# Two transformer layers with differential and top-k attention, gating and per-layer embeddings

A Trainium2 kernel in raw Bass, and a series of changes to it. Each change is traced through the code, then its result is given.

The kernel runs two layers over 256 tokens, held as two blocks of 128 rows in `resid`. SP streams 108 weight units, and each is split into `w_hi` and `w_lo`, so that the tensor engine sums three products per piece into the four `proj` banks of PSUM. `layer_steps` builds one list of steps per layer, in which attention steps from `PLACE` are slotted behind numbered weight pieces, and the tensor, scalar and vector engines walk that list in order. Counting semaphores order the engines: `wait_bank` holds the tensor engine until the previous reader of a bank is done, `unit_used` recycles weight slots, and `at_hi` and `at_lo` publish transposed activations. The `last` steps of the final layer work on the second 512 columns of block 1 in two halves of 256 before SP stores them.

## The inputs

The reference program's inputs, by name, type and shape:

~~~text
x: float32 [1, 256, 1024]
p: float32 [2, 1, 256, 256]
pre_norm_g: float32 [2, 1024]
w_in: float32 [2, 1024, 4420]
w_out: float32 [2, 1024, 1024]
post_norm_g: float32 [2, 1024]
lambda_q1: float32 [2, 64]
lambda_k1: float32 [2, 64]
lambda_q2: float32 [2, 64]
lambda_k2: float32 [2, 64]
subln_g: float32 [2, 128]
w_ple_gate: float32 [2, 1024, 1024]
w_ple_proj: float32 [2, 256, 1024]
ple_norm_g: float32 [2, 1024]
~~~

## The kernel

This version passes the check below. Parts that the changes do not touch are left out, as marked.

~~~python
import math
from contextlib import ExitStack
import concourse.bass as bass
from concourse import mybir
DEPTH, SEQ, D_MODEL, D_PLE = 2, 256, 1024, 256
P = 128
NB = SEQ // P
KT = D_MODEL // P
HEAD = 64
CHUNK = 64
TOPK = min(256, SEQ // 4)
D_HALF = D_MODEL // 2
A_HEADS, B_HEADS, IDX_HEADS = 8, 4, 4
ROT = HEAD // 4
EPS = 1e-6
NEG = -1e30
INADMISSIBLE = -1e38
TAKEN = -3e38
IDX_W = IDX_HEADS * HEAD + HEAD + IDX_HEADS
N = 512
_sizes = [D_HALF, D_HALF, D_HALF, IDX_HEADS * HEAD, HEAD, IDX_HEADS, D_HALF, D_HALF, D_HALF, D_HALF, D_HALF]
_off = [sum(_sizes[:i]) for i in range(len(_sizes))]
COL = dict(QA=_off[0], KA=_off[1], VA=_off[2], IDX=_off[3], GA=_off[6], QB=_off[7], KB=_off[8], VB=_off[9],
           GB=_off[10])
KU = 2
IN_CHUNKS = ["IDX", "QB", "KB", "VB", "QA", "KA", "VA", "GB", "GA"]
UNITS = [("PLE", n, 0, KU, N) for n in range(2)]
for _c in IN_CHUNKS:
    UNITS += [(_c, 0, k, KU, IDX_W if _c == "IDX" else N) for k in range(0, KT, KU)]
WO_K = [4, 6, 0, 2]
for _c in ("WO", "WG"):
    UNITS += [(_c, n, k, KU, N) for n in range(2) for k in (WO_K if _c == "WO" else range(0, KT, KU))]
U = len(UNITS)
FIRST = {}
for _i, _u in enumerate(UNITS):
    FIRST.setdefault(_u[0], _i)
FIRST_OF = {}
for _i, _u in enumerate(UNITS):
    FIRST_OF.setdefault((_u[0], _u[1]), _i)
LAST_OF = {(_u[0], _u[1]): _i for _i, _u in enumerate(UNITS)}
UQ = KT // KU
B0_ORDER = [("PLE", 0), ("PLE", 1)] + [(c, 0) for c in IN_CHUNKS] + [("WO", 0), ("WO", 1), ("WG", 0), ("WG", 1)]
RAW_SLOTS, SLOTS = 5, 10
LENT = range(RAW_SLOTS, RAW_SLOTS + 6)
START = 10
HOLD = 2
LEAD, PACE = 8, 1.75
WARM = 4
UE = KU * N
PLACE = dict(
    lam=15,
    QB=[5, 3],
    KB=[9, 12],
    QA=[25, 29],
    KA=[32, 37],
    S=[12, 15, 18, 34, 42, 44],
    E=[13, 16, 24, 36, 43, 44],
    R=[16, 16, 19, 19, 24, 24, 40, 43, 44, 44, 44, 45],
    PT=[19, 23, 26, 40, 41, 45, 46, 50, 51],
    PV=[20, 25, 28, 42, 52, 52],
    glu=46,
    hv=[21, 27],
    hn=[23, 29],
    topk=[[0, 0, 2, 6, 6, 7, 10, 11], [12, 24, 24, 25, 26, 26, 27, 31]],
    y=[51, 52, 53])
S_WITH = {1: 2, 4: 5}
def layer_steps(L):
    out = []
    def mms(chunk, order, side):
        for i, (u, b) in enumerate(order):
            out.append(("mm", FIRST[chunk] + u, b))
            out.extend(side.get(i, ()))
    both = [(u, b) for u in range(UQ) for b in range(NB)]
    one = lambda b, n=UQ: [(u, b) for u in range(n)]
    ple = [(n, b) for n in range(2) for b in range(NB)]
    t8 = lambda src, b: [("t8", src, b, 0), ("t8", src, b, 1)]
    y8 = lambda b, half: [("t8", "y", b, half)]
    if L == 0:
        i0 = FIRST["IDX"]
# ... lines 80 to 93 left out
    else:
        out += [("ple0", 1, 1, L - 1)]
        mms("PLE", ple, {0: t8("h", 0) + [("psq", 1, 1, L - 1), ("ple1", 1, L - 1)], 2: [("pre", 1, L)]})
        mms("IDX", one(0), {})
        mms("QB", one(0), {1: t8("h", 1), 3: [("TI", 0)]})
        mms("IDX", one(1), {})
        mms("QB", one(1), {2: [("TI", 1)], 3: [("D",)]})
    mid = [[] for _ in range(7 * len(both))]
    placed = [(PLACE["lam"], ("lam",)), (PLACE["glu"], ("glu", 0))]
    for kind in ("S", "E", "R", "PT", "PV"):
        placed += [(i, (kind, n)) for n, i in enumerate(PLACE[kind])]
    for kind in ("hv", "hn"):
        placed += [(i, (kind, b)) for b, i in enumerate(PLACE[kind])]
    for chunk in ("QB", "KB", "QA", "KA"):
        placed += [(i, ("T", chunk, b)) for b, i in enumerate(PLACE[chunk])]
    for b in range(NB):
        placed += [(i, ("topk", b, r)) for r, i in enumerate(PLACE["topk"][b])]
    placed += [(PLACE["y"][0], ("t8", "y", 0, 1)), (PLACE["y"][1], ("t8", "y", 0, 0)), (PLACE["y"][2], ("ylo", 0))]
    rank = {"glu": 0, "PV": 1, "PT": 2, "T": 3, "S": 4, "E": 5, "hv": 6, "hn": 7, "R": 8, "topk": 9,
            "lam": 10, "t8": 11, "ylo": 12}
    for i, step in sorted(placed, key=lambda q: (q[0], 4.5 if q[1] == ("PV", 3) else rank[q[1][0]], q[1][1:])):
        mid[i].append(step)
    for c, chunk in enumerate(["KB", "VB", "QA", "KA", "VA", "GB"]):
        mms(chunk, one(0) + one(1), dict(enumerate(mid[c * len(both):(c + 1) * len(both)])))
    mms("GA", one(0) + one(1), dict(enumerate(mid[6 * len(both):])))
    mixed = [(u, 0) for u in (0, 1, 2, 3, 4)] + [(u, 1) for u in (0, 1)] + [(u, 0) for u in (5, 6, 7)] \
        + [(u, 1) for u in (2, 3, 4, 5, 6, 7)]
    mms("WO", mixed, {0: y8(1, 1), 3: y8(1, 0), 4: [("ylo", 1), ("post0", 0, 0)], 10: [("post0", 0, 1)], 11: [("post1", 0), ("post0", 1, 0)],
                      14: t8("x", 0) + ([("pT", L + 1)] if L + 1 < DEPTH else [])})
    mms("WG", mixed, {0: [("post0", 1, 1)], 1: [("post1", 1)], 3: t8("x", 1), 4: [("ple0", 0, 0, L), ("psq", 0, 0, L)],
                      10: [("ple0", 0, 1, L), ("psq", 0, 1, L)], 11: [("ple1", 0, L), ("ple0", 1, 0, L)],
                      12: ([("pre", 0, L + 1)] if L + 1 < DEPTH else []) + [("psq", 1, 0, L)]})
    if L + 1 == DEPTH:
        out += [("last", 0), ("last", 1), ("last", 2)]
    return out
def all_steps():
    steps = [(L, s) for L in range(DEPTH) for s in layer_steps(L)]
    pieces = [pos for pos, (L, s) in enumerate(steps) if s[0] == "mm"]
    first_use, last_use = {}, {}
# ... lines 133 to 157 left out
def build(nc, x, p, pre_norm_g, w_in, w_out, post_norm_g, lambda_q1, lambda_k1, lambda_q2, lambda_k2, subln_g,
          w_ple_gate, w_ple_proj, ple_norm_g, rope, out):
    fp32, f32r, bf16 = mybir.dt.float32, mybir.dt.float32r, mybir.dt.bfloat16
    ALU, ACT, AX = mybir.AluOpType, mybir.ActivationFunctionType, mybir.AxisListType
    STEPS, HIGH, LOW = all_steps()
    ctx = ExitStack()
    with ctx:
        def sb(name, shape, dt=fp32):
            return ctx.enter_context(nc.sbuf_tensor(name, shape, dt))
        def sem(name):
            return ctx.enter_context(nc.semaphore(name))
# ... lines 169 to 223 left out
        proj = [ctx.enter_context(nc.psum_tensor(f"proj{i}", [P, N], fp32)) for i in range(4)]
        sc = [ctx.enter_context(nc.psum_tensor(f"sc{i}", [P, N], fp32)) for i in range(2)]
        tr = ctx.enter_context(nc.psum_tensor("tr", [P, N], fp32))
        pv = ctx.enter_context(nc.psum_tensor("pv", [P, N], fp32))
# ... lines 228 to 244 left out
        t8_done, at_hi, at_lo = sem("t8_done"), sem("at_hi"), sem("at_lo")
        ptr_done, p_hi_done, p_lo_done = sem("ptr_done"), sem("p_hi_done"), sem("p_lo_done")
        ple_out = sem("ple_out")
        idx_out, z_out, v_out = sem("idx_out"), sem("z_out"), sem("v_out")
        rope_idx, rope_z = sem("rope_idx"), sem("rope_z")
        tr_done, tr_out = sem("tr_done"), sem("tr_out")
        qk_hi_done = sem("qk_hi_done")
        dots_done, relu_done, score_done = sem("dots_done"), sem("relu_done"), sem("score_done")
        mask_done = sem("mask_done")
        s_done, max_done, exp_done, mix_done = (sem(n) for n in ("s_done", "max_done", "exp_done", "mix_done"))
        rec_done = sem("rec_done")
        pv_done, pv_out = sem("pv_done"), sem("pv_out")
        sqh_done, varh_done, rstdh_done = sem("sqh_done"), sem("varh_done"), sem("rstdh_done")
        sig_done, glu_done, y_done = sem("sig_done"), sem("glu_done"), sem("y_done")
        gate_done, ya_done = sem("gate_done"), sem("ya_done")
        wo_scaled, wg_sig, e_done = sem("wo_scaled"), sem("wg_sig"), sem("e_done")
        lam_sum, lam_exp, lam_done = sem("lam_sum"), sem("lam_exp"), sem("lam_done")
        dve_chain, pool_chain = sem("dve_chain"), sem("pool_chain")
        eg_done, stored = sem("eg_done"), sem("stored")
        lent = {g: t for g, t in zip(LENT, [g_ple[:, :], e_g[1], e_g[0],
                                            probs[:, 0:2, :].rearrange("p a n -> p (a n)"),
                                            probs[:, 2:4, :].rearrange("p a n -> p (a n)"), g_norm[:, :]])}
        def raw_turn(g):
            return divmod(g if g < RAW_SLOTS else g - len(LENT), RAW_SLOTS)
        def landing(g, width):
            return (lent[g] if g in LENT else raw[:, raw_turn(g)[1], :])[:, 0:width]
        def landed(g):
            turn, slot = raw_turn(g)
            return (first_in[g - RAW_SLOTS], 16) if g in LENT else (raw_in[slot], 16 * (turn + 1))
        def h_index(L, b, half):
            return 2 * b + half + 1 if L == 0 else 2 * L + 2 + b + 1
        def bank_of(chunk, n, b, L=1):
            if chunk == "PLE":
                return 2 * (n if L == 0 else 1 - n) + b
            if chunk in ("WO", "WG"):
                return (2 if b == 0 else 0) + n
            return 2 + b if chunk == "QB" else b
        def wait_sum(eng, L, chunk, n, b):
            if b == 0:
                eng.wait_ge(b0_done, L * len(B0_ORDER) + B0_ORDER.index((chunk, n)) + 1)
            else:
                eng.wait_ge(unit_used, L * U + LAST_OF[chunk, n] + 1)
        Z_ORDER = ["QB", "KB", "QA", "KA"]
        def z_view(chunk, b):
            half = Z_ORDER.index(chunk) % 2
            return work[:, b, half * N:(half + 1) * N]
        tr_steps = [s for s in layer_steps(0) if s[0] in ("TI", "T", "PT")]
        TRN = len(tr_steps)
        QK_WHOLE = [("QB", 0), ("QA", 0)]
        QK_SPLIT = [s[1:] for s in tr_steps if s[0] == "T" and s[1:] not in QK_WHOLE]
        def tr_index(L, s):
            return L * TRN + tr_steps.index(s) + 1
        def s_task(i):
            g, r = divmod(i, 6)
            if r < 2:
                return g, 0, list(range(r, 8, 2)), P
            q, odd = divmod(r - 2, 2)
            return g, 1, [4 * q + odd, 4 * q + odd + 2], SEQ
        def pt_task(n):
            if n < 3:
                si = [0, 2, 4][n]
                _, b, maps, keys = s_task(si)
                return 0, b, [(m // 2, kt, si, j * keys + kt * P)
                              for j, m in enumerate(maps) for kt in range(b + 1)]
            if n < 5:
                return 1, 0, [(h, 0, 6 + h % 2, h // 2 * P) for h in range(4 * (n - 3), 4 * (n - 2))]
            q, j = divmod(n - 5, 2)
            return 1, 1, [(4 * q + 2 * j + odd, kt, 8 + 2 * q + odd, j * SEQ + kt * P)
                          for kt in range(2) for odd in range(2)]
        PT_OF_S = {}
# ... lines 315 to 317 left out
        PV_TASKS = [[0], [1], [2], [3, 4], [5, 6], [7, 8]]
        PV_OF_PT = {n: m for m, members in enumerate(PV_TASKS) for n in members}
        PV_GROUP = [(0, 0, [0]), (0, 1, [1, 2]), (1, 0, [3]), (1, 1, [4, 5])]
        def s_bank(i):
            return proj[2 + i % 2] if i // 2 in S_WITH.values() else sc[i % 2]
        def pt_slot(n):
            return kT[:, :, :] if n == 8 else pT[:, n % 3, :, :]
        T8_BASE = dict(h=0, y=4, x=8)
        def t8_index(kind, b, half):
            return T8_BASE[kind] + 2 * b + (1 - half if kind == "y" else half)
        NQ = N // 2
        tail_ssq = ssq[:, 1, 1, :]
        def tail_cols(q, tile):
            return tile[:, 1, N + q * NQ:N + (q + 1) * NQ]
        def dots_of(b, odd):
            return [tr, pv][odd][:, 0:2 * P] if b == 0 else sc[odd][:, :]
        block = ctx.enter_context(nc.Block())
        @block.sync
        def _(sp):
            def load_x(b):
                sp.dma_start(resid[:, b, :], x[0, b * P:(b + 1) * P, :]).then_inc(x_in[b], 16)
            sp.dma_start(p_raw[:, :, :], p[0, 0].rearrange("(b p) d -> p b d", p=P)).then_inc(p_in[0], 16)
            for g in range(DEPTH * U):
                L, u = divmod(g, U)
                chunk, n, k0, nk, cols = UNITS[u]
                if chunk == "PLE":
                    src = w_ple_proj[L, :, n * N:(n + 1) * N]
                elif chunk == "WO":
                    src = w_out[L, k0 * P:(k0 + nk) * P, n * N:(n + 1) * N]
                elif chunk == "WG":
                    src = w_ple_gate[L, k0 * P:(k0 + nk) * P, n * N:(n + 1) * N]
                else:
                    src = w_in[L, k0 * P:(k0 + nk) * P, COL[chunk]:COL[chunk] + cols]
                if g > LENT[-1]:
                    sp.wait_ge(lo_done, g - RAW_SLOTS + 1 if raw_turn(g)[0] > 1 else raw_turn(g)[1] + 1)
                sp.dma_start(landing(g, nk * cols).rearrange("p (k n) -> p k n", k=nk),
                             src.rearrange("(k p) n -> p k n", p=P)).then_inc(landed(g)[0], 16)
                if g == 1:
                    load_x(0)
                    load_x(1)
                elif g == 5:
                    sp.dma_start(rot_tab[:, :, :], rope.rearrange("(b p) r -> p b r", p=P)).then_inc(rope_in, 16)
            for i in range(2 * NB):
                b, n = divmod(i, 2)
                sp.wait_ge(x2_done, (DEPTH - 1) * 4 + i + 1)
                sp.dma_start(out[0, b * P:(b + 1) * P, n * N:(n + 1) * N], resid[:, b, n * N:(n + 1) * N])\
                    .then_inc(stored, 16)
            sp.wait_ge(stored, 16 * 2 * NB)
        @block.gpsimd
        def _(pool):
            chain = [0]
            def link(ins):
                chain[0] += 1
                ins.then_inc(pool_chain, 1)
                pool.wait_ge(pool_chain, chain[0])
            def bcast(vec):
                return vec.partition_broadcast(P)
            def load_p(L):
                pool.dma_start(p_raw[:, :, :], p[L, 0].rearrange("(b p) d -> p b d", p=P)).then_inc(p_in[L], 16)
            def load_small(L):
                for i, v in enumerate((lambda_q1, lambda_q2, lambda_k1, lambda_k2)):
                    pool.dma_start(lam_in[:, i, :], bcast(v[L, :])).then_inc(small_in, 16)
                pool.dma_start(g_sub[:, :], bcast(subln_g[L, :])).then_inc(small_in, 16)
# ... lines 381 to 392 left out
                def table(t, cols):
                    return t[:, b:b + 1, cols].to_broadcast([P, heads, cols.stop - cols.start])
# ... lines 395 to 401 left out
            def inv_sqrt(i, L, b):
                pool.wait_ge(var_done[i], L * 2 + b + 1)
                nc.gpsimd.tensor_tensor(rstd[:, i, b:b + 1], var[:, i, b:b + 1], minus_half[:, 0:1],
                                        ALU.pow).then_inc(rstd_done[i], 1)
# ... lines 406 to 457 left out
        def _(act):
            def copy(dst, src, scale=1.0):
                return nc.scalar.activation(dst, src, ACT.Copy, scale=scale)
            def square_resid(L, b):
                nc.scalar.activation(work[:, b, :], resid[:, b, :], ACT.Square, scale=D_MODEL ** -0.5,
                                     accum_out=ssq[:, 0, b, 0:1]).then_inc(sq_done[0], 1)
            def emb_copy(L, n, b):
                wait_sum(act, L, "PLE", n, b)
                if L > 0:
                    act.wait_ge(e_done, (L - 1) * 4 + 2 * b + n + 1)
                copy(emb[:, b, n * N:(n + 1) * N], proj[bank_of("PLE", n, b, L)][:, :]).then_inc(ple_out, 1)
            def gate_sigmoid(L, chunk, b):
                if chunk == "GA":
                    act.wait_ge(y_done, L * 2 + b + 1)
                elif L > 0:
                    act.wait_ge(t8_done, (L - 1) * 12 + t8_index("y", b, 0) + 1)
                nc.scalar.activation(gate[:, b, :], proj[bank_of(chunk, 0, b)][:, :], ACT.Sigmoid).then_inc(sig_done, 1)
            act.dma_start(g8[:, :], pre_norm_g[0, :].rearrange("(k p) -> k p", p=P)).then_inc(g8_in, 16)
            act.wait_ge(const_done, 2)
            copy(lam_e[:, :], minus_half[:, 0:2])
            for pos, (L, s) in enumerate(STEPS):
                for g in HIGH[pos]:
                    nk, cols = UNITS[g % U][3:]
                    act.wait_ge(*landed(g))
                    if g == 0:
                        copy(w_hi[:, 0, 0:N], landing(0, N)).then_inc(half_hi, 1)
                        copy(w_hi[:, 0, N:UE], landing(0, UE)[:, N:UE]).then_inc(hi_done, 1)
                        continue
                    if g >= SLOTS:
                        act.wait_ge(unit_used, g - SLOTS + 1)
                    copy(w_hi[:, g % SLOTS, 0:nk * cols], landing(g, nk * cols)).then_inc(hi_done, 1)
                kind = s[0]
                if kind == "mm":
# ... lines 491 to 516 left out
                elif kind == "pT":
                    m = s[1]
                    act.wait_ge(ptr_done, m + 1)
                    copy(p_hi[:, :, :, :].rearrange("p b k t -> p (b k t)"), (pv if m else sc[1])[:, :])\
                        .then_inc(p_hi_done, 1)
                elif kind == "emb":
                    emb_copy(L, s[1], s[2])
# ... lines 524 to 530 left out
                elif kind == "ta":
                    b, half = s[1:]
                    act.wait_ge(t8_done, t8_index("h", b, half) + 1)
                    copy(act_hi[:, b, 4 * half:4 * half + 4, :].rearrange("p k t -> p (k t)"), sc[half][:, :])\
                        .then_inc(at_hi, 1)
                elif kind == "t8":
                    i = t8_index(s[1], s[2], s[3])
                    if s[1] == "y" and s[3] == 0:
                        act.wait_ge(ya_done, L * 2 + s[2] + 1)
                        copy(act_hi[:, s[2], 0:4, :], y_mix[1][s[2]]).then_inc(at_hi, 1)
                        continue
                    act.wait_ge(t8_done, L * 12 + i + 1)
                    copy(act_hi[:, s[2], 4 * s[3]:4 * s[3] + 4, :].rearrange("p k t -> p (k t)"),
                         sc[i % 2][:, :]).then_inc(at_hi, 1)
                elif kind == "TI":
                    b = s[1]
# ... lines 547 to 577 left out
                elif kind == "PT":
                    n = s[1]
                    act.wait_ge(tr_done, tr_index(L, s))
                    if 3 <= n < 8:
                        act.wait_ge(pv_done, L * 6 + PV_OF_PT[n - 3] + 1)
                    copy(pt_slot(n).rearrange("p t q -> p (t q)"), tr[:, :]).then_inc(tr_out, 1)
                elif kind == "PV":
                    for g, b, members in PV_GROUP:
# ... lines 586 to 596 left out
                elif kind == "post0":
                    b, n = s[1:]
                    wait_sum(act, L, "WO", n, b)
                    if b == 1:
                        act.wait_ge(sq_done[1], L * 4 + n + 1)
                    nc.scalar.activation(gate[:, n, :], proj[bank_of("WO", n, b)][:, :], ACT.Square,
                                         scale=D_MODEL ** -0.5, accum_out=ssq[:, 1, b, n:n + 1]).then_inc(sq_done[1], 1)
                elif kind == "ple0":
                    b, n, M = s[1:]
                    wait_sum(act, M, "WG", n, b)
                    half = work[:, b, n * N:(n + 1) * N]
                    nc.scalar.activation(half, proj[bank_of("WG", n, b)][:, :], ACT.Sigmoid).then_inc(wg_sig, 1)
                elif kind == "psq":
                    b, n, M = s[1:]
                    half = work[:, b, n * N:(n + 1) * N]
                    act.wait_ge(e_done, M * 4 + 2 * b + n + 1)
                    if 2 * b + n:
                        act.wait_ge(sq_done[2], M * 4 + 2 * b + n)
                    nc.scalar.activation(gate[:, 1, :], half, ACT.Square, scale=D_MODEL ** -0.5,
                                         accum_out=ssq[:, 2, b, n:n + 1]).then_inc(sq_done[2], 1)
                elif kind == "last" and s[1] == 0:
                    wait_sum(act, L, "WG", 1, 1)
                    for q in range(2):
                        nc.scalar.activation(tail_cols(q, work), proj[bank_of("WG", 1, 1)][:, q * NQ:(q + 1) * NQ],
                                             ACT.Sigmoid).then_inc(wg_sig, 1)
                elif kind == "last" and s[1] == 1:
                    act.wait_ge(sq_done[2], L * 4 + 3)
                    for q in range(2):
                        act.wait_ge(e_done, L * 4 + 4 + q)
                        nc.scalar.activation(gate[:, 1, q * NQ:(q + 1) * NQ], tail_cols(q, work), ACT.Square,
                                             scale=D_MODEL ** -0.5, accum_out=tail_ssq[:, q:q + 1])\
                            .then_inc(sq_done[2], 1)
                elif kind == "lam":
                    act.wait_ge(lam_sum, L + 1)
                    nc.scalar.activation(lam_e[:, :], lam_s[:, :], ACT.Exp).then_inc(lam_exp, 1)
        @block.vector
        def _(dve):
            chain = [0]
            def link(ins):
                chain[0] += 1
                ins.then_inc(dve_chain, 1)
                dve.wait_ge(dve_chain, chain[0])
            def lambda_of(L):
                lam_init = 0.8 - 0.6 * math.exp(-0.3 * L)
                dve.wait_ge(small_in, 16 * 5 * (L + 1))
                link(nc.vector.tensor_tensor(lam_in[:, 0:2, :], lam_in[:, 0:2, :], lam_in[:, 2:4, :], ALU.mult))
                nc.vector.tensor_reduce(lam_s[:, :], lam_in[:, 0:2, :], AX.X, ALU.add).then_inc(lam_sum, 1)
                nc.vector.tensor_scalar(g_sub[:, :], g_sub[:, :], 1.0 - lam_init, None, ALU.mult)
                dve.wait_ge(lam_exp, L + 1)
                nc.vector.tensor_scalar(neg_lam[:, :], lam_e[:, 1:2], lam_e[:, 0:1], -lam_init, ALU.subtract, ALU.add)\
                    .then_inc(lam_done, 1)
            def add_eps(i, L, b, parts):
                dve.wait_ge(sq_done[i], parts * (L * 2 + b + 1))
                if parts == 2:
                    nc.vector.tensor_scalar(var[:, i, b:b + 1], ssq[:, i, b, 0:1], ssq[:, i, b, 1:2], EPS, ALU.add,
                                            ALU.add).then_inc(var_done[i], 1)
                else:
                    nc.vector.tensor_scalar(var[:, i, b:b + 1], ssq[:, i, b, 0:1], EPS, None, ALU.add)\
                        .then_inc(var_done[i], 1)
            for pos, (L, s) in enumerate(STEPS):
# ... lines 657 to 663 left out
                if kind in ("mm", "glu"):
# ... lines 665 to 671 left out
                    nc.vector.tensor_tensor(gate[:, b, :], proj[bank_of(chunk, n, b)][:, :], gate[:, b, :], ALU.mult)\
                        .then_inc(glu_done, 1)
                    dve.wait_ge(glu_done, i)
                    if g == 0:
                        dve.wait_ge(pv_out, L * 4 + b + 1)
# ... lines 677 to 685 left out
                elif kind == "plo" or kind == "pT" and s[1] > 0:
                    m = s[1] if kind == "pT" else 0
                    dve.wait_ge(p_hi_done, m + 1)
                    nc.vector.tensor_tensor(p_lo[:, :, :, :].rearrange("p b k t -> p (b k t)"),
                                            (pv if m else sc[1])[:, :],
# ... lines 691 to 711 left out
                elif kind == "tl":
                    b, half = s[1:]
                    dve.wait_ge(at_hi, t8_index("h", b, half) + 1)
                    cols = act_hi[:, b, 4 * half:4 * half + 4, :].rearrange("p k t -> p (k t)")
                    nc.vector.tensor_tensor(act_lo[:, b, 4 * half:4 * half + 4, :].rearrange("p k t -> p (k t)"),
                                            sc[half][:, :], cols.bitcast(fp32), ALU.subtract).then_inc(at_lo, 1)
                elif kind == "t8":
                    i = t8_index(s[1], s[2], s[3])
                    if s[1] == "y" and s[3] == 0:
# ... lines 721 to 726 left out
                        continue
                    dve.wait_ge(at_hi, L * 12 + i + 1)
                    nc.vector.tensor_tensor(act_lo[:, s[2], 4 * s[3]:4 * s[3] + 4, :].rearrange("p k t -> p (k t)"),
                                            sc[i % 2][:, :],
                                            act_hi[:, s[2], 4 * s[3]:4 * s[3] + 4, :].rearrange("p k t -> p (k t)")
                                            .bitcast(fp32), ALU.subtract).then_inc(at_lo, 1)
                elif kind == "ylo":
                    b = s[1]
                    dve.wait_ge(at_hi, L * 12 + t8_index("y", b, 0) + 1)
                    nc.vector.tensor_tensor(act_lo[:, b, 0:4, :], y_mix[1][b], act_hi[:, b, 0:4, :].bitcast(fp32),
                                            ALU.subtract).then_inc(at_lo, 1)
# ... lines 738 to 853 left out
                elif kind == "ple0":
                    b, n, M = s[1:]
                    half = work[:, b, n * N:(n + 1) * N]
                    dve.wait_ge(wg_sig, M * 4 + 2 * b + n + 1)
                    nc.vector.tensor_tensor(half, half, emb[:, b, n * N:(n + 1) * N], ALU.mult).then_inc(e_done, 1)
                    dve.wait_ge(e_done, M * 4 + 2 * b + n + 1)
# ... lines 860 to 862 left out
                elif kind == "last" and s[1] == 0:
                    dve.wait_ge(sq_done[2], L * 4 + 3)
                    nc.vector.tensor_scalar(var[:, 1, 1:2], ssq[:, 2, 1, 0:1], EPS, None, ALU.add)
                    for q in range(2):
                        dve.wait_ge(wg_sig, L * 4 + 4 + q)
                        nc.vector.tensor_tensor(tail_cols(q, work), tail_cols(q, work), tail_cols(q, emb), ALU.mult)\
                            .then_inc(e_done, 1)
                elif kind == "last":
# ... lines 871 to 873 left out
                    nc.vector.tensor_tensor(e_g[1][:, N + q * NQ:N + (q + 1) * NQ], tail_cols(q, work),
                                            g_ple[:, N + q * NQ:N + (q + 1) * NQ], ALU.mult).then_inc(eg_done, 1)
                    if q == 0:
                        dve.wait_ge(sq_done[2], L * 4 + 5)
# ... lines 878 to 886 left out
                elif kind == "ple1":
# ... lines 888 to 890 left out
                    for n in range(2):
                        cols = slice(n * N, (n + 1) * N)
                        nc.vector.scalar_tensor_tensor(resid[:, b, cols], e_g[b][:, cols], rstd[:, 2, b:b + 1],
                                                       resid[:, b, cols], ALU.mult, ALU.add).then_inc(x2_done, 1)
        @block.tensor
        def _(pe):
            def wait_bank(L, chunk, n, b):
                prev = L - 1
                if chunk == "PLE":
                    if L > 0:
                        pe.wait_ge(wg_sig, prev * 4 + (1 if n == 0 else 3) + b)
                elif chunk == "IDX":
                    pe.wait_ge(ple_out, L * 4 + (2 if L else 0) + b + 1)
                elif chunk == "QB":
                    pe.wait_ge(ple_out, L * 4 + (0 if L else 2) + b + 1)
                elif chunk == "KB":
                    pe.wait_ge(idx_out, L * 2 + b + 1)
                elif chunk == "VB":
                    pe.wait_ge(z_out, L * 8 + 2 + b + 1)
                elif chunk == "QA":
                    pe.wait_ge(v_out, L * 4 + b + 1)
                elif chunk == "KA":
                    pe.wait_ge(z_out, L * 8 + 4 + b + 1)
                elif chunk == "VA":
                    pe.wait_ge(z_out, L * 8 + 6 + b + 1)
                elif chunk == "GB":
                    pe.wait_ge(v_out, L * 4 + 2 + b + 1)
                elif chunk == "GA":
                    pe.wait_ge(glu_done, L * 4 + b + 1)
                elif chunk == "WO" and b == 0:
                    pe.wait_ge(max_done, L * 12 + 12)
                elif chunk == "WO":
                    pe.wait_ge(glu_done, L * 4 + 2 + n + 1)
                else:
                    pe.wait_ge(wo_scaled, L * 4 + 2 * b + n + 1)
            def wait_tr(L, s):
                i = tr_index(L, s)
                if i > 1:
                    pe.wait_ge(tr_out, i - 1)
            def opening_bank(u, b):
                chunk, n, k0, nk, cols = UNITS[u]
                return proj[bank_of(chunk, n, b, 0)][:, 0:cols]
            def high_part(u, b):
                chunk, n, k0, nk, cols = UNITS[u]
                pe.wait_ge(hi_done, u + 1)
                if chunk == "PLE":
                    pe.wait_ge(p_hi_done, 1)
                else:
                    pe.wait_ge(at_hi, t8_index("h", b, k0 // 4) + 1)
                for k in range(nk):
                    nc.tensor.matmul(opening_bank(u, b), (p_hi if chunk == "PLE" else act_hi)[:, b, k0 + k, :],
                                     w_hi[:, u, k * cols:(k + 1) * cols], start=(u == FIRST_OF[chunk, n] and k == 0),
                                     stop=False)
            def rest_part(u, b):
                chunk, n, k0, nk, cols = UNITS[u]
                if chunk == "PLE":
                    pe.wait_ge(p_lo_done, 1)
                else:
                    pe.wait_ge(at_lo, t8_index("h", b, k0 // 4) + 1)
                for k in range(nk):
                    nc.tensor.matmul(opening_bank(u, b), (p_lo if chunk == "PLE" else act_lo)[:, b, k0 + k, :],
                                     w_hi[:, u, k * cols:(k + 1) * cols], start=False, stop=False)
            def logits(L, n, g, b, keys):
                for j in range(N // keys):
                    for part in range(1 if b == 0 else 3):
                        for odd in range(2):
                            m = s_task(2 * n + odd)[2][j]
                            rows = slice(odd * HEAD, (odd + 1) * HEAD)
                            if b == 0:
                                q, k = qT[g][rows, m // 2, 0:P], kT[rows, m // 2, :]
# ... lines 961 to 966 left out
                            if end and j == N // keys - 1:
                                ins.then_inc(s_done, 1)
            def low_part(u, b, src_hi):
                chunk, n, k0, nk, cols = UNITS[u]
                ps = proj[bank_of(chunk, n, b, 0)][:, 0:cols]
                pe.wait_ge(lo_done, u + 1)
                for k in range(nk):
                    last = nc.tensor.matmul(ps, src_hi[:, b, k0 + k, :], w_lo[:, u, k * cols:(k + 1) * cols],
                                            start=False, stop=(u == LAST_OF[chunk, n] and k == nk - 1))
                return last
# ... lines 977 to 979 left out
            for pos, (L, s) in enumerate(STEPS):
                kind = s[0]
                if kind == "mm":
# ... lines 983 to 985 left out
                    ps = proj[bank_of(chunk, n, b, L)][:, 0:cols]
                    first_u = u == FIRST_OF[chunk, n]
                    if L == 0 and chunk in ("PLE", "IDX"):
                        last = low_part(u, b, p_hi if chunk == "PLE" else act_hi)
                        if b == 1:
                            last.then_inc(unit_used, 1)
                        elif u == LAST_OF[chunk, n]:
                            last.then_inc(b0_done, 1)
                        continue
                    if first_u:
                        wait_bank(L, chunk, n, b)
                    pe.wait_ge(lo_done, g + 1)
                    if chunk == "PLE":
                        pe.wait_ge(p_lo_done, L + 1)
                        src_hi, src_lo = p_hi, p_lo
                    else:
                        src = "y" if chunk == "WO" else "x" if chunk == "WG" else "h"
                        pe.wait_ge(at_lo, L * 12 + t8_index(src, b, k0 // 4) + 1)
                        src_hi, src_lo = act_hi, act_lo
                    for k in range(nk):
                        hi = w_hi[:, g % SLOTS, k * cols:(k + 1) * cols]
                        lo = w_lo[:, g % SLOTS, k * cols:(k + 1) * cols]
                        last_k = u == LAST_OF[chunk, n] and k == nk - 1
                        nc.tensor.matmul(ps, src_hi[:, b, k0 + k, :], hi, start=(first_u and k == 0), stop=False)
                        nc.tensor.matmul(ps, src_hi[:, b, k0 + k, :], lo, start=False, stop=False)
                        last = nc.tensor.matmul(ps, src_lo[:, b, k0 + k, :], hi, start=False, stop=last_k)
                    if b == 1:
                        last.then_inc(unit_used, 1)
                    elif last_k:
                        last.then_inc(b0_done, 1)
                elif kind == "h0":
                    pe.wait_ge(p_hi_done, 1)
                    for k in range(KU):
                        pe.wait_ge(*((half_hi, 1) if k == 0 else (hi_done, 1)))
                        for b in range(NB):
                            nc.tensor.matmul(opening_bank(0, b), p_hi[:, b, k, :], w_hi[:, 0, k * N:(k + 1) * N],
                                             start=(k == 0), stop=False)
                    for b in range(NB):
                        rest_part(0, b)
# ... lines 1025 to 1043 left out
                elif kind == "g8":
                    pe.wait_ge(g8_in, 16)
                    nc.tensor.transpose(sc[0][:, 0:KT], g8[:, :], ident[0:KT, 0:KT]).then_inc(g8_tr, 1)
                elif kind == "gb":
                    half = s[1]
# ... lines 1049 to 1054 left out
                elif kind == "pT":
                    m = s[1]
                    pe.wait_ge(p_in[m], 16)
                    if m > 0:
                        pe.wait_ge(pv_out, m * 4)
# ... lines 1060 to 1174 left out
_INS = ["x", "p", "pre_norm_g", "w_in", "w_out", "post_norm_g", "lambda_q1", "lambda_k1", "lambda_q2", "lambda_k2",
        "subln_g", "w_ple_gate", "w_ple_proj", "ple_norm_g"]
def kernel(**inputs):
# ... lines 1178 to 1183 left out
    for name in _INS:
        a = _np.ascontiguousarray(inputs[name])
        arrays[f"in_{name}_dram"] = a
        args.append(nc.dram_tensor(f"in_{name}_dram", a.shape, _mybir.dt.from_np(a.dtype), kind="ExternalInput").ap())
# ... lines 1188 to 1192 left out
    args.append(nc.dram_tensor("rope_dram", table.shape, _mybir.dt.float32, kind="ExternalInput").ap())
    args.append(nc.dram_tensor("out_0_dram", (1, SEQ, D_MODEL), _mybir.dt.float32, kind="ExternalOutput").ap())
# ... lines 1195 to 1198 left out
~~~

## The check

Each version is built for the chip and then run in the instruction-level simulator with its race detector on. The run must end, and the outputs must be finite and agree with the reference within bounds. A version can fail by a data race (a PSUM bank conflict among them), a semaphore race, a deadlock, NaN or inf, wrong values, a read of memory that it has not written, or a refusal by the build. The simulator fills memory that was never written with NaN and refuses most reads of bytes that still belong to an earlier tile.

## Change 1, to the kernel above

~~~diff
--- before.py
+++ after.py
@@ -53,12 +53,12 @@
     KB=[9, 12],
     QA=[25, 29],
     KA=[32, 37],
-    S=[12, 15, 18, 34, 42, 44],
-    E=[13, 16, 24, 36, 43, 44],
+    S=[12, 15, 18, 34, 42, 43],
+    E=[13, 16, 24, 36, 42, 43],
     R=[16, 16, 19, 19, 24, 24, 40, 43, 44, 44, 44, 45],
     PT=[19, 23, 26, 40, 41, 45, 46, 50, 51],
     PV=[20, 25, 28, 42, 52, 52],
-    glu=46,
+    glu=47,
     hv=[21, 27],
     hn=[23, 29],
     topk=[[0, 0, 2, 6, 6, 7, 10, 11], [12, 24, 24, 25, 26, 26, 27, 31]],
@@ -111,7 +111,7 @@
     placed += [(PLACE["y"][0], ("t8", "y", 0, 1)), (PLACE["y"][1], ("t8", "y", 0, 0)), (PLACE["y"][2], ("ylo", 0))]
     rank = {"glu": 0, "PV": 1, "PT": 2, "T": 3, "S": 4, "E": 5, "hv": 6, "hn": 7, "R": 8, "topk": 9,
             "lam": 10, "t8": 11, "ylo": 12}
-    for i, step in sorted(placed, key=lambda q: (q[0], 4.5 if q[1] == ("PV", 3) else rank[q[1][0]], q[1][1:])):
+    for i, step in sorted(placed, key=lambda q: (q[0], 5.5 if q[1] == ("PV", 3) else rank[q[1][0]], q[1][1:])):
         mid[i].append(step)
     for c, chunk in enumerate(["KB", "VB", "QA", "KA", "VA", "GB"]):
         mms(chunk, one(0) + one(1), dict(enumerate(mid[c * len(both):(c + 1) * len(both)])))
@@ -261,6 +261,7 @@
         lam_sum, lam_exp, lam_done = sem("lam_sum"), sem("lam_exp"), sem("lam_done")
         dve_chain, pool_chain = sem("dve_chain"), sem("pool_chain")
         eg_done, stored = sem("eg_done"), sem("stored")
+        tail_sum = sem("tail_sum")
         lent = {g: t for g, t in zip(LENT, [g_ple[:, :], e_g[1], e_g[0],
                                             probs[:, 0:2, :].rearrange("p a n -> p (a n)"),
                                             probs[:, 2:4, :].rearrange("p a n -> p (a n)"), g_norm[:, :]])}
@@ -275,10 +276,10 @@
             return 2 * b + half + 1 if L == 0 else 2 * L + 2 + b + 1
         def bank_of(chunk, n, b, L=1):
             if chunk == "PLE":
-                return 2 * (n if L == 0 else 1 - n) + b
+                return 2 * n + b
             if chunk in ("WO", "WG"):
-                return (2 if b == 0 else 0) + n
-            return 2 + b if chunk == "QB" else b
+                return 2 * b + n
+            return 2 + b if chunk in ("QB", "GA") else b
         def wait_sum(eng, L, chunk, n, b):
             if b == 0:
                 eng.wait_ge(b0_done, L * len(B0_ORDER) + B0_ORDER.index((chunk, n)) + 1)
@@ -327,6 +328,7 @@
             return T8_BASE[kind] + 2 * b + (1 - half if kind == "y" else half)
         NQ = N // 2
         tail_ssq = ssq[:, 1, 1, :]
+        tail_bank = [proj[3], tr]
         def tail_cols(q, tile):
             return tile[:, 1, N + q * NQ:N + (q + 1) * NQ]
         def dots_of(b, odd):
@@ -615,10 +617,10 @@
                     nc.scalar.activation(gate[:, 1, :], half, ACT.Square, scale=D_MODEL ** -0.5,
                                          accum_out=ssq[:, 2, b, n:n + 1]).then_inc(sq_done[2], 1)
                 elif kind == "last" and s[1] == 0:
-                    wait_sum(act, L, "WG", 1, 1)
                     for q in range(2):
-                        nc.scalar.activation(tail_cols(q, work), proj[bank_of("WG", 1, 1)][:, q * NQ:(q + 1) * NQ],
-                                             ACT.Sigmoid).then_inc(wg_sig, 1)
+                        act.wait_ge(tail_sum, q + 1)
+                        nc.scalar.activation(tail_cols(q, work), tail_bank[q][:, 0:NQ], ACT.Sigmoid)\
+                            .then_inc(wg_sig, 1)
                 elif kind == "last" and s[1] == 1:
                     act.wait_ge(sq_done[2], L * 4 + 3)
                     for q in range(2):
@@ -900,9 +902,9 @@
                     if L > 0:
                         pe.wait_ge(wg_sig, prev * 4 + (1 if n == 0 else 3) + b)
                 elif chunk == "IDX":
-                    pe.wait_ge(ple_out, L * 4 + (2 if L else 0) + b + 1)
+                    pe.wait_ge(ple_out, L * 4 + b + 1)
                 elif chunk == "QB":
-                    pe.wait_ge(ple_out, L * 4 + (0 if L else 2) + b + 1)
+                    pe.wait_ge(ple_out, L * 4 + 2 + b + 1)
                 elif chunk == "KB":
                     pe.wait_ge(idx_out, L * 2 + b + 1)
                 elif chunk == "VB":
@@ -916,11 +918,9 @@
                 elif chunk == "GB":
                     pe.wait_ge(v_out, L * 4 + 2 + b + 1)
                 elif chunk == "GA":
-                    pe.wait_ge(glu_done, L * 4 + b + 1)
-                elif chunk == "WO" and b == 0:
                     pe.wait_ge(max_done, L * 12 + 12)
                 elif chunk == "WO":
-                    pe.wait_ge(glu_done, L * 4 + 2 + n + 1)
+                    pe.wait_ge(glu_done, L * 4 + 2 * b + n + 1)
                 else:
                     pe.wait_ge(wo_scaled, L * 4 + 2 * b + n + 1)
             def wait_tr(L, s):
@@ -1002,6 +1002,21 @@
                         src = "y" if chunk == "WO" else "x" if chunk == "WG" else "h"
                         pe.wait_ge(at_lo, L * 12 + t8_index(src, b, k0 // 4) + 1)
                         src_hi, src_lo = act_hi, act_lo
+                    if (L, chunk, n, b) == (DEPTH - 1, "WG", 1, 1):
+                        for q in range(2):
+                            for k in range(nk):
+                                half = slice(k * cols + q * NQ, k * cols + (q + 1) * NQ)
+                                hi, lo = w_hi[:, g % SLOTS, half], w_lo[:, g % SLOTS, half]
+                                last_k = u == LAST_OF[chunk, n] and k == nk - 1
+                                nc.tensor.matmul(tail_bank[q][:, 0:NQ], src_hi[:, b, k0 + k, :], hi,
+                                                 start=(first_u and k == 0), stop=False)
+                                nc.tensor.matmul(tail_bank[q][:, 0:NQ], src_hi[:, b, k0 + k, :], lo, start=False,
+                                                 stop=False)
+                                last = nc.tensor.matmul(tail_bank[q][:, 0:NQ], src_lo[:, b, k0 + k, :], hi,
+                                                        start=False, stop=last_k)
+                            if last_k:
+                                last.then_inc(tail_sum, 1)
+                        continue
                     for k in range(nk):
                         hi = w_hi[:, g % SLOTS, k * cols:(k + 1) * cols]
                         lo = w_lo[:, g % SLOTS, k * cols:(k + 1) * cols]
~~~

The change renumbers the `proj` banks and matching `wait_bank` waits, moves several attention steps and `glu`, and splits the final WG sum into two halves in `proj[3]` and `tr`, signalled by `tail_sum`. Two things are to be checked: whether every earlier reader of `tr` has finished before the second half opens there, and whether GA's `max_done` wait covers all reads of the score tiles in `proj[2]` and `proj[3]`.

Among the placed steps, the last to read `tr` are the PT copies, up to place 51. WG's block 1 opens only after `at_lo` counts for "x", which VectorE raises behind ACT's `at_hi` copy. Both come later in queues that the Trainium skill's PSUM page calls strict FIFO, so `tr` is free. `s_bank` puts tasks 4, 5, 10 and 11 in `proj[2]` and `proj[3]`; GA asks `max_done` for all 12 tasks, and S and E end at 43, ahead of piece 48.

The order of the products is a third matter. GB's pieces are 40 to 47, block 1 being 44 to 47, and `mms` appends a side step after its piece. VectorE's branch `if kind in ("mm", "glu"):` multiplies the step's own `bank_of(chunk, n, b)`. Only `("glu", 0)` is separate, so block 1's product rides on a GB piece. Its sum is whole at piece 47, GB's last, and `glu=47` comes after that piece.

`glu_done` numbers GB's blocks 1 and 2. Block 1's product raises it from 0 to 1, then `dve.wait_ge(glu_done, i)` asks for 2. The missing increment is block 0's product, behind this wait in the same queue, so VectorE waits for itself.

Verdict: it deadlocks.

Result: the version deadlocked.

~~~text
DeadlockException: Deadlock detected!
simulate(): machine quiescent with 12 timeline(s) still parked — deadlock:
  Core 0: DVE waits for an instruction of its own.
  Core 0: DVE is stuck at I-1615 (EventSemaphore, just before kernel.py:679): glu_done (Sem173) is 1 and must be >= 2. DVE I-1618 (TensorTensor, kernel.py:674) would add 1, but comes 2 instructions after this wait, on the same engine; 6 more instructions would add to it.
  Core 0: PL is stuck at I-371 (TensorTensor, kernel.py:406): var_done1 (Sem135) is 0 and must be >= 1. DVE I-1668 (TensorScalarPtr, kernel.py:653) would add 1, but comes 30 instructions after I-1615, where DVE is stuck; 3 more instructions would add to it.
[cut]
~~~

## Change 2, to the kernel above

~~~diff
--- before.py
+++ after.py
@@ -53,8 +53,8 @@
     KB=[9, 12],
     QA=[25, 29],
     KA=[32, 37],
-    S=[12, 15, 18, 34, 42, 44],
-    E=[13, 16, 24, 36, 43, 44],
+    S=[12, 15, 18, 34, 42, 43],
+    E=[13, 16, 24, 36, 42, 43],
     R=[16, 16, 19, 19, 24, 24, 40, 43, 44, 44, 44, 45],
     PT=[19, 23, 26, 40, 41, 45, 46, 50, 51],
     PV=[20, 25, 28, 42, 52, 52],
@@ -111,7 +111,7 @@
     placed += [(PLACE["y"][0], ("t8", "y", 0, 1)), (PLACE["y"][1], ("t8", "y", 0, 0)), (PLACE["y"][2], ("ylo", 0))]
     rank = {"glu": 0, "PV": 1, "PT": 2, "T": 3, "S": 4, "E": 5, "hv": 6, "hn": 7, "R": 8, "topk": 9,
             "lam": 10, "t8": 11, "ylo": 12}
-    for i, step in sorted(placed, key=lambda q: (q[0], 4.5 if q[1] == ("PV", 3) else rank[q[1][0]], q[1][1:])):
+    for i, step in sorted(placed, key=lambda q: (q[0], 5.5 if q[1] == ("PV", 3) else rank[q[1][0]], q[1][1:])):
         mid[i].append(step)
     for c, chunk in enumerate(["KB", "VB", "QA", "KA", "VA", "GB"]):
         mms(chunk, one(0) + one(1), dict(enumerate(mid[c * len(both):(c + 1) * len(both)])))
@@ -261,6 +261,7 @@
         lam_sum, lam_exp, lam_done = sem("lam_sum"), sem("lam_exp"), sem("lam_done")
         dve_chain, pool_chain = sem("dve_chain"), sem("pool_chain")
         eg_done, stored = sem("eg_done"), sem("stored")
+        tail_sum = sem("tail_sum")
         lent = {g: t for g, t in zip(LENT, [g_ple[:, :], e_g[1], e_g[0],
                                             probs[:, 0:2, :].rearrange("p a n -> p (a n)"),
                                             probs[:, 2:4, :].rearrange("p a n -> p (a n)"), g_norm[:, :]])}
@@ -275,10 +276,10 @@
             return 2 * b + half + 1 if L == 0 else 2 * L + 2 + b + 1
         def bank_of(chunk, n, b, L=1):
             if chunk == "PLE":
-                return 2 * (n if L == 0 else 1 - n) + b
+                return 2 * n + b
             if chunk in ("WO", "WG"):
-                return (2 if b == 0 else 0) + n
-            return 2 + b if chunk == "QB" else b
+                return 2 * b + n
+            return 2 + b if chunk in ("QB", "GA") else b
         def wait_sum(eng, L, chunk, n, b):
             if b == 0:
                 eng.wait_ge(b0_done, L * len(B0_ORDER) + B0_ORDER.index((chunk, n)) + 1)
@@ -327,6 +328,7 @@
             return T8_BASE[kind] + 2 * b + (1 - half if kind == "y" else half)
         NQ = N // 2
         tail_ssq = ssq[:, 1, 1, :]
+        tail_bank = [proj[3], tr]
         def tail_cols(q, tile):
             return tile[:, 1, N + q * NQ:N + (q + 1) * NQ]
         def dots_of(b, odd):
@@ -615,10 +617,10 @@
                     nc.scalar.activation(gate[:, 1, :], half, ACT.Square, scale=D_MODEL ** -0.5,
                                          accum_out=ssq[:, 2, b, n:n + 1]).then_inc(sq_done[2], 1)
                 elif kind == "last" and s[1] == 0:
-                    wait_sum(act, L, "WG", 1, 1)
                     for q in range(2):
-                        nc.scalar.activation(tail_cols(q, work), proj[bank_of("WG", 1, 1)][:, q * NQ:(q + 1) * NQ],
-                                             ACT.Sigmoid).then_inc(wg_sig, 1)
+                        act.wait_ge(tail_sum, q + 1)
+                        nc.scalar.activation(tail_cols(q, work), tail_bank[q][:, 0:NQ], ACT.Sigmoid)\
+                            .then_inc(wg_sig, 1)
                 elif kind == "last" and s[1] == 1:
                     act.wait_ge(sq_done[2], L * 4 + 3)
                     for q in range(2):
@@ -900,9 +902,9 @@
                     if L > 0:
                         pe.wait_ge(wg_sig, prev * 4 + (1 if n == 0 else 3) + b)
                 elif chunk == "IDX":
-                    pe.wait_ge(ple_out, L * 4 + (2 if L else 0) + b + 1)
+                    pe.wait_ge(ple_out, L * 4 + b + 1)
                 elif chunk == "QB":
-                    pe.wait_ge(ple_out, L * 4 + (0 if L else 2) + b + 1)
+                    pe.wait_ge(ple_out, L * 4 + 2 + b + 1)
                 elif chunk == "KB":
                     pe.wait_ge(idx_out, L * 2 + b + 1)
                 elif chunk == "VB":
@@ -916,11 +918,9 @@
                 elif chunk == "GB":
                     pe.wait_ge(v_out, L * 4 + 2 + b + 1)
                 elif chunk == "GA":
-                    pe.wait_ge(glu_done, L * 4 + b + 1)
-                elif chunk == "WO" and b == 0:
                     pe.wait_ge(max_done, L * 12 + 12)
                 elif chunk == "WO":
-                    pe.wait_ge(glu_done, L * 4 + 2 + n + 1)
+                    pe.wait_ge(glu_done, L * 4 + 2 * b + n + 1)
                 else:
                     pe.wait_ge(wo_scaled, L * 4 + 2 * b + n + 1)
             def wait_tr(L, s):
~~~

The change renumbers the `proj` banks and their waits, places the last scores and exponentials earlier, and makes the final sigmoids read `tail_bank` after waiting on `tail_sum`. Two things are to be checked: whether the tensor engine writes both `tail_bank` halves and raises `tail_sum` to the awaited counts, and whether each `wait_bank` count names the last reader of the bank that `bank_of` now returns.

ACT's `last` step 0 executes `act.wait_ge(tail_sum, q + 1)`, asking for 1 and then 2. The name `tail_sum` is created by this diff, whose only other use of it is that wait, so no unchanged line can raise it. The tensor engine still sums WG, n = 1, block 1, through `ps`, which is `proj[3]`, and ends with `last.then_inc(unit_used, 1)`. The count stays 0.

ACT therefore parks before its first tail sigmoid. `wg_sig` stands at 7: four from layer 0, three from the last layer's `ple0` steps. VectorE's `dve.wait_ge(wg_sig, L * 4 + 4 + q)` needs 8, which that sigmoid would give. `x2_done` stands at 6, and SP's store of block 1 waits for 7. All three stay parked.

The bank counts hold: IDX and QB follow PLE's n = 0 and n = 1 copies, and WO in bank 2b + n follows product 2b + n + 1. A second fault is that no WG product reaches `tr`, which the second sigmoid reads; the wait stops ACT before that read.

Verdict: it deadlocks.

Result: the version deadlocked.

~~~text
DeadlockException: Deadlock detected!
simulate(): machine quiescent with 13 timeline(s) still parked — deadlock:
  Core 0: ACT is stuck at I-1249 (Activation, kernel.py:622): tail_sum (Sem187) is 0 and must be >= 1. Nothing found on this core adds to it.
  Core 0: SP is stuck at I-266 (DMACopy, kernel.py:365): x2_done (Sem142) is 6 and must be >= 7. DVE I-2210 (TensorScalarPtr, kernel.py:887) would add 1, but comes 6 instructions after I-2200, where DVE is stuck; 1 more instruction would add to it.
  Core 0: DVE is stuck at I-2200 (TensorTensor, kernel.py:870): wg_sig (Sem178) is 7 and must be >= 8. ACT I-1249 (Activation, kernel.py:622) would add 1, but ACT is stuck at it; 1 more instructi
~~~

## Change 3, to the kernel above

~~~diff
--- before.py
+++ after.py
@@ -275,10 +275,10 @@
             return 2 * b + half + 1 if L == 0 else 2 * L + 2 + b + 1
         def bank_of(chunk, n, b, L=1):
             if chunk == "PLE":
-                return 2 * (n if L == 0 else 1 - n) + b
+                return 2 * n + b
             if chunk in ("WO", "WG"):
-                return (2 if b == 0 else 0) + n
-            return 2 + b if chunk == "QB" else b
+                return 2 * b + n
+            return 2 + b if chunk in ("QB", "GA") else b
         def wait_sum(eng, L, chunk, n, b):
             if b == 0:
                 eng.wait_ge(b0_done, L * len(B0_ORDER) + B0_ORDER.index((chunk, n)) + 1)
@@ -327,6 +327,7 @@
             return T8_BASE[kind] + 2 * b + (1 - half if kind == "y" else half)
         NQ = N // 2
         tail_ssq = ssq[:, 1, 1, :]
+        tail_bank = [proj[3], tr]
         def tail_cols(q, tile):
             return tile[:, 1, N + q * NQ:N + (q + 1) * NQ]
         def dots_of(b, odd):
@@ -336,7 +337,7 @@
         def _(sp):
             def load_x(b):
                 sp.dma_start(resid[:, b, :], x[0, b * P:(b + 1) * P, :]).then_inc(x_in[b], 16)
-            sp.dma_start(p_raw[:, :, :], p[0, 0].rearrange("(b p) d -> p b d", p=P)).then_inc(p_in[0], 16)
+            sp.dma_start(p_raw[:, :, :], p[0, 0].rearrange("(q j) d -> q j d", j=2)).then_inc(p_in[0], 16)
             for g in range(DEPTH * U):
                 L, u = divmod(g, U)
                 chunk, n, k0, nk, cols = UNITS[u]
~~~

The change renumbers the banks in `bank_of`, defines `tail_bank`, and loads the first layer's `p_raw` with adjacent row pairs on each partition. Two things are to be checked: whether the unchanged counts in `wait_bank` still cover the previous reader of each renumbered bank, and whether `p_raw[:, b, :]` holds the same tokens as block `b` of `resid` and `emb`.

In layer 1, QB follows PLE n = 1 in bank 2 + b but waits only for `ple_out` 4 + b + 1. IDX of the same block runs earlier on the tensor engine and has already waited for 4 + 2 + b + 1, the n = 1 copy. WO block 0 follows GB in banks 0 and 1 with a `max_done` wait, yet GA's pieces before it waited for `glu_done` L·4 + 1 and L·4 + 2, GB's products. GA's own wait is raised by VectorE from place 46 on, behind the last E at 44. WO block 1 waits for products L·4 + 3 and L·4 + 4, GA's in banks 2 and 3, and layer 1's PLE waits for the `wg_sig` counts of the WG sums in its banks. The banks are covered, and `tail_bank` is unused.

The new load `"(q j) d -> q j d"` has the shape [128, 2, 256] of `p_raw` and puts token 2q + j at `[q, j]`. `load_x` puts token 128b + q on partition q of `resid[:, b, :]`. `p_hi[:, b, k, :]` makes the rows of `emb[:, b]`, which multiply `work[:, b]` row by row.

2q = q holds only for q = 0, and 2q + 1 = 128 + q only for q = 127. The other 254 tokens take another token's embedding in layer 0; token 130 takes row 5. `resid` carries this into layer 1, so the outputs are wrong.

Verdict: it gives wrong values.

Result: the version gave wrong values.

~~~text
output 0 (1, 256, 1024): relative error 8.297e-01 (under 2e-2 is asked for); farthest at (0, 224, 180): -7.7596282958984375 for 2.3978466987609863
~~~
